# A change to a kernel

A Trainium2 kernel in raw Bass. Each change is traced through the code before it is run; then its result is given, and at the end why.

## The inputs

From the reference program:

~~~python
D_MODEL = 2048
BATCH = 1
SEQ = 256
DEPTH = 1
HEAD_DIM = 64
SCALE = HEAD_DIM ** -0.5
Q_BLOCK = 128
NORM_EPS = 1e-6
NEG = -1e30
TINY = 1e-30
DIL_GROUPS = ((128, 1), (512, 4), (2048, 16))
N_DIL_GROUPS = 3
A_HEADS = 8
A_WIDTH = A_HEADS * HEAD_DIM
B_HEADS = 16
B_KV_GROUPS = 2
B_HEADS_PER_GROUP = B_HEADS // B_KV_GROUPS
CMP_LEN = 32
CMP_STRIDE = 16
CMP_HIDDEN = 256
SEL_LEN = 64
SEL_TOPK = 16
SEL_LOCAL = 2
FORCED_SCORE = 1e6
WIN = 512
B_WIDTH = B_HEADS * HEAD_DIM
C_HEADS = 8
C_VDIM = 2 * HEAD_DIM
C_WIDTH = C_HEADS * C_VDIM
N_BUCKETS = 32
BIAS_MAX_DIST = 2048
N_BIAS_A = N_DIL_GROUPS * A_HEADS
N_BIAS_HEADS = N_BIAS_A + B_HEADS + C_HEADS
D_FF = 4 * D_MODEL
N_BRANCHES = 3
IN_SPLITS = (
    3 * N_DIL_GROUPS * A_HEADS * HEAD_DIM,
    B_HEADS * HEAD_DIM,
    6 * B_KV_GROUPS * HEAD_DIM,
    3 * B_HEADS,
    C_HEADS * 2 * HEAD_DIM,
    C_HEADS * 2 * HEAD_DIM,
    C_HEADS * C_VDIM,
    N_BRANCHES * D_MODEL,
)
IN_COLS = sum(IN_SPLITS)
def setup_inputs(seed: int = 0) -> dict:
    key = jax.random.key(seed)
    ks = jax.random.split(key, 24)
    f32 = jnp.float32
    L = DEPTH
    def w(k, shape, fan_in):
        return jax.random.normal(k, shape, f32) * fan_in ** -0.5
    def gain(k, shape):
        return 1.0 + 0.02 * jax.random.normal(k, shape, f32)
    return {
        "x": jax.random.normal(ks[0], (BATCH, SEQ, D_MODEL), f32),
        "rel_bias": 0.2 * jax.random.normal(ks[1], (N_BUCKETS, N_BIAS_HEADS), f32),
        "w_in": w(ks[2], (L, D_MODEL, IN_COLS), D_MODEL),
        "cmp_k_pos": 0.2 * jax.random.normal(ks[3], (L, CMP_LEN, HEAD_DIM), f32),
        "cmp_v_pos": 0.2 * jax.random.normal(ks[4], (L, CMP_LEN, HEAD_DIM), f32),
        "cmp_k_w1": w(ks[5], (L, CMP_LEN * HEAD_DIM, CMP_HIDDEN), CMP_LEN * HEAD_DIM),
        "cmp_k_w2": w(ks[6], (L, CMP_HIDDEN, HEAD_DIM), CMP_HIDDEN),
        "cmp_v_w1": w(ks[7], (L, CMP_LEN * HEAD_DIM, CMP_HIDDEN), CMP_LEN * HEAD_DIM),
        "cmp_v_w2": w(ks[8], (L, CMP_HIDDEN, HEAD_DIM), CMP_HIDDEN),
        "diff_lambda": 0.1 * jax.random.normal(ks[9], (L, 4, HEAD_DIM), f32),
        "diff_norm": gain(ks[10], (L, C_VDIM)),
        "w_branch_a": w(ks[11], (L, A_WIDTH, D_MODEL), A_WIDTH),
        "w_branch_b": w(ks[12], (L, B_WIDTH, D_MODEL), B_WIDTH),
        "w_branch_c": w(ks[13], (L, C_WIDTH, D_MODEL), C_WIDTH),
        "w_out": w(ks[14], (L, D_MODEL, D_MODEL), D_MODEL),
        "norm_mix_pre": gain(ks[15], (L, D_MODEL)),
        "norm_mix_post": gain(ks[16], (L, D_MODEL)),
        "norm_mlp_pre": gain(ks[17], (L, D_MODEL)),
        "norm_mlp_post": gain(ks[18], (L, D_MODEL)),
        "w_up": w(ks[19], (L, D_MODEL, D_FF), D_MODEL),
        "w_down": w(ks[20], (L, D_FF, D_MODEL), D_FF),
    }
def setup_inputs(seed=0):
    import zlib
    import numpy as np
    out = dict(_drawn_inputs(seed))
    spreads = {}
    factors = {'cmp_k_pos': 78.403,
     'diff_lambda': 3.712,
     'diff_norm': 3.6,
     'norm_mix_post': 10.626,
     'norm_mlp_pre': 36.152,
     'norm_mlp_post': 60.346,
     'cmp_v_pos': 2.842}
    for name, (base, spread) in spreads.items():
        noise = np.random.default_rng([zlib.crc32(name.encode()), seed]).standard_normal(out[name].shape)
        drawn = base * np.exp(spread * noise) if base else spread * noise
        out[name] = jnp.asarray(drawn.astype(out[name].dtype))
    for name, factor in factors.items():
        out[name] = (out[name] * factor).astype(out[name].dtype)
    return out
~~~

## The kernel

This version passes the check below. Parts that the changes do not touch are left out, as marked.

~~~python
import math
from collections import namedtuple
from contextlib import ExitStack
import concourse.bass as bass
from concourse import mybir
from concourse.alu_op_type import AluOpType as ALU
F32 = mybir.dt.float32
F32R = mybir.dt.float32r
ACT = mybir.ActivationFunctionType
AX = mybir.AxisListType.X
P = 128
D = 2048
# ... lines 13 to 16 left out
W = 512
UR = 2
RING = 4
LEAD = 3
# ... lines 21 to 27 left out
A_Q, A_K, A_V = 0, 1536, 3072
# ... lines 29 to 31 left out
B_LAST = 304
CH = KC // UR
ORDER = [("qk_a", 6, CH), ("v_a", 3, CH), ("q_b", 2, CH), ("kv_b", 2, CH), ("qk_c", 4, CH), ("v_c", 2, CH),
         ("gate", 12, CH), ("branch", 4, 10), ("out", 4, CH),
         ("up0", 8, CH), ("down0", 4, 16), ("up1", 8, CH), ("down1", 4, 16)]
U0, C0 = {}, {}
_u = _c0 = 0
for _n, _c, _k in ORDER:
    U0[_n], C0[_n] = _u, _c0
# ... lines 41 to 102 left out
class Pos:
    def __init__(self, k, per=0, i=0):
        self.k, self.per, self.i = k, per, i
    def __add__(self, n):
        return Pos(self.k + n, self.per, self.i)
    def count(self, n=0):
        if isinstance(self.i, int):
            return self.k + n + self.per * self.i
        return self.i * self.per + (self.k + n)
    def loads(self):
        r = 16 * (self.k // RING + 1)
        if isinstance(self.i, int):
            return r + 16 * (self.per // RING) * self.i
        return self.i * (16 * (self.per // RING)) + r
# ... lines 117 to 119 left out
def trunk(nc, x, rel_bias, w_in, cmp_k_pos, cmp_v_pos, cmp_k_w1, cmp_k_w2, cmp_v_w1, cmp_v_w2, diff_lambda,
# ... lines 121 to 127 left out
    def sem(name):
        if name not in sems:
            sems[name] = ctx.enter_context(nc.semaphore(name))
        return sems[name]
# ... lines 132 to 175 left out
    raw = put("ring", "raw", [P, RING, UR, W])
    w_hi = put("ring", "w_hi", [P, RING, UR, W], F32R)
    w_lo = put("ring", "w_lo", [P, RING, UR, W], F32R)
# ... lines 179 to 190 left out
    x_in = put("u", "x_in", [P, 2, D], at=0)
# ... lines 192 to 235 left out
    w_in_v = w_in.rearrange("l (c p) n -> p (l c) n", p=P)
# ... lines 237 to 244 left out
    QUERIES = {"a": q_a, "b": q_b, "c": q_c}
    KEYS = {"a": k_a, "b": k_b, "c": k_c}
    def value(p, s, d):
        pr = PAIRS[p]
        if pr.kind == "a":
            col = 512 * (p % 3) + 64 * (2 * (p // 3) + d)
            return v_a[:, s, col:col + 64]
        if pr.kind == "b":
            h, br = divmod(p - NA, 2)
            return v_b[:, s, br, 64 * (h // 4):64 * (h // 4) + 64]
        return v_c[:, s, P * (p - NAB):P * (p - NAB) + P]
    def row_part(t):
        return slice(0, P) if t == 0 else slice(P, 3 * P)
    block = ctx.enter_context(nc.Block())
    @block.sync
    def _(sp):
        def load(u, slot, view, kc, col, cols=W):
            wait(sp, sem("lo_ready"), u.count(1 - RING))
            sp.dma_start(raw[:, slot, :, 0:cols], view[:, kc:kc + UR, bass.ds(col, cols)]).then_inc(
                sem(f"raw_loaded{slot}"), 16)
# ... lines 265 to 283 stand in the diff
        with sp.Fori(0, 3) as i:
            chunk(Pos(U0["v_a"], CH, i), w_in_v, 0, CH, i * W + A_V)
        for c in range(2):
            chunk(Pos(U0["q_b"] + CH * c), w_in_v, 0, CH, B_Q + W * c)
        chunk(Pos(U0["kv_b"]), w_in_v, 0, CH, B_KV)
        chunk(Pos(U0["kv_b"] + CH), w_in_v, 0, CH, B_KV + W, B_LAST)
        with sp.Fori(0, 2) as i:
            chunk(Pos(U0["qk_c"], 2 * CH, i), w_in_v, 0, CH, i * W + C_Q)
            chunk(Pos(U0["qk_c"] + CH, 2 * CH, i), w_in_v, 0, CH, i * W + C_K)
        with sp.Fori(0, 2) as i:
            chunk(Pos(U0["v_c"], CH, i), w_in_v, 0, CH, i * W + C_V)
        def store_gates(c):
            sp.wait_ge(sem("evac_s"), Pos(S0["gate"] + 2, 2, c).count())
            sp.dma_start(gate_dram[:, bass.ds(c, 1), :].rearrange("p a n -> p (a n)"),
                         stage[:, 0, :, :].rearrange("p t n -> p (t n)")).then_inc(sem("gates_stored"), 16)
        for c in range(2):
            chunk(Pos(U0["gate"] + CH * c), w_in_v, 0, CH, M_G + W * c)
        with sp.Fori(2, 12) as i:
            chunk(Pos(U0["gate"], CH, i), w_in_v, 0, STORE_AT, i * W + M_G)
            store_gates(i - 2)
            chunk(Pos(U0["gate"] + STORE_AT, CH, i), w_in_v, UR * STORE_AT, CH - STORE_AT, i * W + M_G, s0=STORE_AT)
        def load_gates(n, b):
            sp.wait_ge(sem("gates_stored"), 16 * (4 * b + n + 1))
            wait(sp, sem("merge_done"), n - 1)
            sp.dma_start(gates_in[:, n % 2, b, :, :].rearrange("p t n -> p (t n)"), gate_dram[:, 4 * b + n, :]
                         ).then_inc(sem(f"gates_loaded{n % 2}_{b}"), 16)
        for n in range(4):
            gates_at = {4: [(0, 2)] if n else [], 6: [] if n else [(0, 2)], 7: [(1, 0)], 9: [(1, 1)]}
            for b in range(3):
                for j in range(BR_UNITS[b]):
                    before = sum(BR_UNITS[:b]) + j
                    chunk(Pos(U0["branch"] + 10 * n + before), w_br_v[b], UR * j, 1, W * n, s0=(10 * n + before) % RING)
                    if n == 0 and before == 2:
                        store_gates(10)
                    if n == 0 and before == 3:
                        sp.wait_ge(sem("o_split_lo"), 10)
# ... lines 320 to 326 left out
                            load_gates(n + ahead, branch)
        with sp.Fori(0, 4) as i:
            chunk(Pos(U0["out"], CH, i), w_out_v, 0, CH, i * W)
        def up(h, i):
            for c in range(2):
                chunk(Pos(U0[f"up{h}"] + CH * c, 2 * CH, i), w_up_v, 0, CH, i * (2 * W) + (h * DFF // 2 + W * c))
        def down(h, i):
            chunk(Pos(U0[f"down{h}"], 16, i), w_down_v, 32 * h, 16, i * W)
        for h in range(2):
            with sp.Fori(0, 4) as i:
                up(h, i)
            with sp.Fori(0, 4) as i:
                down(h, i)
        stores = 0
        for t in range(2):
            for lo, hi in RESULT_COLS[t]:
                stores += 1
                sp.wait_ge(sem("result_ready"), stores)
                sp.dma_start(out[0, t * P:(t + 1) * P, lo:hi], mid[:, t, lo:hi]).then_inc(sem("stored"), 16)
# ... lines 346 to 352 stand in the diff
        load(dmask[:, :], distance_mask)
        load(rel[:, :], rel_bias)
        load(bmask[:, :, :], block_mask)
        load(lam_rows[:, :, :], bass.AP(diff_lambda.tensor, 0, [[0, P], [HD, 4], [1, HD]]))
        load(c_gain[:, :], bass.AP(diff_norm.tensor, 0, [[1, P], [1, 1]]))
        pool.wait_ge(sem("table_ready"), 1)
        pool.dma_start(bias_table, table[:, :]).then_inc(sem("table_stored"), 16)
        pool.memset(blocks_t[:, :, :, 2 * NCMP:32], 0.0).then_inc(sem("blocks_zero"), 1)
        pool.wait_ge(sem("blocks_zero"), 1)
        pool.wait_ge(sem("table_stored"), 16)
        for p, pr in enumerate(PAIRS):
            for d in range(2):
                m = 2 * p + d
                wait(pool, sem("logits_ready"), m - 3)
                pool.dma_start(bias[:, m % 4, :], hankel[pr.row + pr.row_step * d]).then_inc(
                    sem(f"bias_loaded{m % 4}"), 16)
        def load_w1(v, i, slot):
            dst, src = ((w1k, cmp_k_w1), (w1v, cmp_v_w1))[v]
            pool.wait_ge(sem("unit_used"), XS + slot)
# ... lines 372 to 402 left out
    def _(pe):
        def unit(u, slot, hi, lo, kc, pair, cols=W, first=False, last=False, free=None):
            pe.wait_ge(sem("lo_ready"), u.count(1))
            for t in range(2):
# ... lines 407 to 409 left out
                acc = ps[:, 2 * pair + t, 0:cols]
                for k in range(UR):
                    tok = slice(t * P, (t + 1) * P)
                    a, b = first and k == 0, last and k == UR - 1
                    pe.matmul(acc, hi[:, kc + k, tok], w_hi[:, slot, k, 0:cols], start=a, stop=False)
                    pe.matmul(acc, hi[:, kc + k, tok], w_lo[:, slot, k, 0:cols], start=False, stop=False)
                    mm = pe.matmul(acc, lo[:, kc + k, tok], w_hi[:, slot, k, 0:cols], start=False, stop=b)
# ... lines 417 to 419 left out
        def chunk(u, n, hi, lo, kc, pair, cols=W, s0=0, between=(), free=None, before_last=None, ends=True):
            for j in range(n):
                if before_last and j == n - 2:
                    before_last()
                unit(u + j, (s0 + j) % RING, hi, lo, kc + UR * j, pair, cols, j == 0, ends and j == n - 1,
                     free if j == 0 else None)
                if j == 1:
                    for f in between:
                        f()
        def half_pass(u, n, hi, lo, kc, t, first=0, before=None, free=()):
            for name, value in free:
                wait(pe, sem(name), value)
            tok = slice(t * P, (t + 1) * P)
            for j in range(first, n):
# ... lines 434 to 436 left out
                slot, c = (u + j).k % RING, kc + UR * j
                for k in range(UR):
                    a, b = j == 0 and k == 0, j == n - 1 and k == UR - 1
                    pe.matmul(ps[:, t, :], hi[:, c + k, tok], w_hi[:, slot, k, :], start=a, stop=False)
                    pe.matmul(ps[:, t, :], hi[:, c + k, tok], w_lo[:, slot, k, :], start=False, stop=False)
                    mm = pe.matmul(ps[:, t, :], lo[:, c + k, tok], w_hi[:, slot, k, :], start=False, stop=b)
# ... lines 443 to 456 left out
        def first_chunk(k, u, src, ready, free, also=None):
            def pair(g):
                ready(g)
                wait(pe, sem(f"h_lo{k}"), 2 * (g - 3))
                for c in range(2):
                    for t in range(2):
                        kc = 2 * g + c
                        tr = pe.transpose(ps[:, 2 + g % 4, 256 * c + P * t:256 * c + P * t + P],
                                          src[:, t, kc * P:(kc + 1) * P], ident[:, :])
                tr.then_inc(sem(f"h_t{k}"), 1)
            warm(14)
            norm_transpose()
            pair(0)
            pair(1)
            warm(10)
            first_unit(free)
            for j in range(CH):
                if j > 0:
                    pe.wait_ge(sem(f"h_lo{k}"), 2 * j + 2)
                    unit(u + j, j % RING, h_hi, h_lo, UR * j, 0, W, False, j == CH - 1)
                if j + 2 < CH:
                    pair(j + 2)
                if also and j in also:
                    also[j]()
            pe.wait_ge(sem(f"h_lo{k}"), 2 * CH)
# ... lines 482 to 487 left out
        def columns_transpose():
# ... lines 489 to 491 left out
        def first_unit(free):
            tokens = [slice(0, P), slice(P, SEQ)]
            pe.wait_ge(sem("hi_ready"), 1)
            pe.wait_ge(sem("h_hi0"), 2)
            for t, tok in enumerate(tokens):
                for k in range(UR):
                    pe.matmul(ps[:, t, :], h_hi[:, k, tok], w_hi[:, 0, k, :], start=k == 0, stop=False)
            pe.wait_ge(sem("h_lo0"), 2)
            for t, tok in enumerate(tokens):
                for k in range(UR):
                    pe.matmul(ps[:, t, :], h_lo[:, k, tok], w_hi[:, 0, k, :], start=False, stop=False)
            pe.wait_ge(sem("lo_ready"), 1)
            for t, tok in enumerate(tokens):
                for k in range(UR):
                    mm = pe.matmul(ps[:, t, :], h_hi[:, k, tok], w_lo[:, 0, k, :], start=False, stop=False)
            mm.then_inc(sem("unit_used"), 1)
        pe.wait_ge(sem("ident_loaded"), 16)
        def bias_table_product():
            pe.wait_ge(sem("const_loaded"), 16 * 6)
            pe.matmul(ps[0:48, 6, :], rel[:, :], onehot[:, :], start=True, stop=True).then_inc(sem("table_mm"), 1)
        def stage_tiles(slot):
            return lambda q, h: stage[:, slot, h, q * P:(q + 1) * P]
        def pair_free(name, n, i=0):
            per = 2 if name.startswith("qk") else 1
            return [[("evac_v", Pos(V0[name] + n, per, i).count())], [("evac_s", Pos(S0[name] + n, per, i).count())]]
        def tiles_out(t, slot, name, n, per=0, i=0):
            e, es = Pos(V0[name] + n, per, i), Pos(S0[name] + n, per, i)
            return lambda: transposed(t, stage_tiles(slot), [("evac_v", e.count()), ("evac_s", es.count())])
        def qk(name, i, between):
# ... lines 521 to 528 stand in the diff
        with pe.Fori(1, 3) as i:
            qk("qk_a", i, [tiles_out(Pos(T0["qk_a"] - 1, 2, i), 1, "qk_a", 0, 2, i)])
        def taken(c, t):
            if c < 10:
                return ("evac_s", S0["q_b"] + c + 1) if t else ("evac_v", V0["q_b"] + c + 1)
            return "evac_s", S0["gate"] + 2 * (c - 10) + 1 + t
        def slot_half(n, t):
            c, s = divmod(n, CH)
            cols = B_LAST if c == 3 else W
            pe.wait_ge(sem("lo_ready"), XS + n + 1)
            if s == 0:
                if c == -3:
                    name, value = taken(-5, t)
                    pe.wait_ge(sem(name), value)
                elif t:
                    name, value = taken(c - 1, 0)
                    pe.wait_ge(sem(name), value)
                elif c == -2:
                    pe.wait_ge(sem("tevac_v"), 6)
# ... lines 548 to 551 left out
            acc, tok, slot = ps[:, slot_bank(c, t), 0:cols], slice(t * P, (t + 1) * P), n % RING
            for k in range(UR):
                kc = UR * s + k
                pe.matmul(acc, h_hi[:, kc, tok], w_hi[:, slot, k, 0:cols], start=kc == 0, stop=False)
                pe.matmul(acc, h_hi[:, kc, tok], w_lo[:, slot, k, 0:cols], start=False, stop=False)
                mm = pe.matmul(acc, h_lo[:, kc, tok], w_hi[:, slot, k, 0:cols], start=False, stop=kc == KC - 1)
# ... lines 558 to 585 left out
        def scores(p):
# ... lines 587 to 592 left out
            half = [slice(0, 64), slice(64, 128)]
# ... lines 594 to 634 left out
        def compress_first(v):
# ... lines 636 to 640 left out
            for c in range(KC):
                strip = slice(32 * (c % 4), 32 * (c % 4) + 32)
# ... lines 643 to 721 left out
        for n in range(4):
            for b in range(3):
# ... lines 724 to 728 left out
                chunk(Pos(U0["branch"] + 10 * n + before), BR_UNITS[b], o_hi, o_lo, BR_KC[b], BR_PAIR[b],
                      s0=(10 * n + before) % RING, between=between,
                      free=[[("evac_v", V0["branch"] + 2 * (3 * n + b - 3) + 1 + h if n else 0),
                             ("evac_s", S0["branch"] if n == 0 and b == 1 else 0)] for h in range(2)])
        def plain(name, i, n, hi, lo, between=(), before_last=None):
# ... lines 734 to 741 left out
            chunk(Pos(U0[name], n, i), n, hi, lo, 0, i if name == "out" else 0, free=free, between=between,
# ... lines 743 to 748 left out
        def mid_pair(n):
            halves, g = ([n // 4], n % 4) if n < 8 else ([0, 1], n - 4)
            for t in halves:
                name, value = MID_READY[t, g // 2]
                pe.wait_ge(sem(name), value)
            wait(pe, sem("h_lo2"), 2 * (n - 3))
            for c in range(2):
                for t in halves:
                    kc = 2 * g + c
                    tr = pe.transpose(ps[:, 2 + g % 4, 256 * c + P * t:256 * c + P * t + P],
                                      mid[:, t, kc * P:(kc + 1) * P], ident[:, :])
            tr.then_inc(sem("h_t2"), 1)
        u3 = Pos(U0["out"] + 3 * CH)
        chunk(u3, 4, h_hi, h_lo, 0, 0, free=[[("evac_v", V0["out"] + 1 + t)] for t in range(2)], ends=False)
        half_pass(u3, CH, h_hi, h_lo, 0, 0, 4)
        half_pass(u3, CH, h_hi, h_lo, 0, 1, 4, {7: lambda: [mid_pair(0), mid_pair(1)]})
        def up_first():
            u = Pos(U0["up0"])
            for t in range(2):
                for j in range(4):
                    pe.wait_ge(sem("h_lo2"), 2 * (4 * t + j) + 2)
                    pe.wait_ge(sem("lo_ready"), (u + j).count(1))
                    for k in range(UR):
                        kc, tok = UR * j + k, slice(t * P, (t + 1) * P)
# ... lines 773 to 777 left out
                    for n in ({0: [2], 1: [3], 2: [4, 5]}, {0: [6], 1: [7], 2: [8], 3: [9]})[t].get(j, ()):
                        mid_pair(n)
            for j in range(4, CH):
                pe.wait_ge(sem("h_lo2"), 2 * (j + 4) + 2)
                unit(u + j, j % RING, h_hi, h_lo, UR * j, 3, W, False, j == CH - 1)
                if j + 2 < CH:
                    mid_pair(j + 6)
# ... lines 785 to 808 left out
        chunk(u3, 12, u_hi, u_lo, 0, 0, free=[[("evac_v", V0["down1"] + 5 + t)] for t in range(2)], ends=False)
# ... lines 810 to 813 left out
    def _(act):
        def split(u, slot):
            if isinstance(u.count(), int) and u.count() >= UNITS:
                return
            act.wait_ge(sem(f"raw_loaded{slot}"), u.loads())
            wait(act, sem("unit_used"), u.count(1 - RING))
            act.activation(w_hi[:, slot, :, :], raw[:, slot, :, :], ACT.Copy).then_inc(sem("hi_ready"), 1)
        def chunk(u, n, s0=0, after=None, early=None):
            for j in range(n):
                if early and j == n - 1:
                    early()
                split(u + (j + LEAD), (s0 + j + LEAD) % RING)
                for f in (after or {}).get(j, ()):
                    f()
# ... lines 828 to 838 left out
            act.activation(dst, ps[:, T_BANK:T_BANK + 2, :].rearrange("p b (a n) -> p (b a) n", a=2), ACT.Copy,
                           scale=scale).then_inc(sem("tevac_s"), 1)
        def square(k, t, b, src):
            return act.activation(squares[:, :], src, ACT.Square, accum_out=ssq_parts[:, k, t, b])
        def root_step(k):
            act.wait_ge(sem(f"rstd_steps{k}"), 2)
            act.activation(root[:, k, :], mean[:, k, :], ACT.Sqrt).then_inc(sem(f"root{k}"), 1)
        def first_chunk(k, u, src, ready):
            def pair(g):
                act.wait_ge(sem(f"h_t{k}"), g + 1)
                for c in range(2):
                    kc = 2 * g + c
                    act.activation(h_hi[:, kc, :], ps[:, 2 + g % 4, 256 * c:256 * c + 256], ACT.Copy,
                                   scale=columns[:, 8 * k + kc:8 * k + kc + 1]).then_inc(sem(f"h_hi{k}"), 1)
            act.wait_ge(sem("columns_ready"), 1)
            for g in range(2):
                pair(g)
            if k == 0:
                split(Pos(0), 0)
# ... lines 858 to 866 stand in the diff
                square(k, t, slice(b, b + 1), src[:, t, W * b:W * b + W]).then_inc(sem(f"squared{k}"), 1)
            root_step(k)
        act.dma_start(rows64[0:16, :], norm_mix_pre.rearrange("l (c p) -> (l c) p", p=P)).then_inc(
            sem("norm_loaded"), 16)
        for dst, src in ((rows64[16:32, :], norm_mlp_pre.rearrange("l (c p) -> (l c) p", p=P)),
                         (rows64[32:48, :], cmp_k_pos.rearrange("l (c a) d -> (l c) (a d)", a=2)),
                         (rows64[48:64, :], cmp_v_pos.rearrange("l (c a) d -> (l c) (a d)", a=2))):
# ... lines 874 to 880 stand in the diff
            return {2: [lambda: t_out(t, dst[:, bass.ds(first + 2, 2), :])]}
        def qk(name, i, q_dst, k_dst, after):
            u = Pos(U0[name], 2 * CH, i)
            if after is not FIRST:
                chunk(u, CH, after=after)
            copy_out(stage[:, 0, 1, :], 0, (u.count(CH), 1), rstd_q[:, 1:2])
            chunk(u + CH, CH, after=tiles(Pos(T0[name], 2, i), q_dst, i * 4))
            copy_out(stage[:, 1, 1, :], 1, (u.count(2 * CH), 1), rstd_s)
        qk("qk_a", 0, q_a, k_a, FIRST)
        act.wait_ge(sem("lam_steps"), 2)
        act.activation(lam2[:, 2:4], lam2[:, 0:2], ACT.Exp).then_inc(sem("lam_exp"), 1)
        with act.Fori(1, 3) as i:
            qk("qk_a", i, q_a, k_a, tiles(Pos(T0["qk_a"] - 1, 2, i), k_a, i * 4 - 4))
        def evacuate(c):
            act.wait_ge(sem("unit_used"), XS + CH * (c + 1))
            scale = rstd_q[:, 1:2] if c in (0, 1, 4, 6) else rstd_s
            cols = B_LAST if c == 3 else W
            if c >= 8:
                act.wait_ge(sem("pv_done"), NA)
            dst = stage[:, c % 2, 1, 0:cols]
# ... lines 901 to 904 left out
            act.activation(dst, ps[:, slot_bank(c, 1), 0:cols], ACT.Copy, scale=scale).then_inc(sem("evac_s"), 1)
# ... lines 906 to 998 left out
        for n in SLOTS:
# ... lines 1000 to 1002 left out
            split(Pos(XS + n + LEAD), (s + LEAD) % RING)
# ... lines 1004 to 1019 left out
        for n in range(4):
            chunk(Pos(U0["branch"] + 10 * n), 10, s0=(10 * n) % RING, after={5: [] if n == 0 else [
# ... lines 1022 to 1043 left out
        def out_squares(t):
# ... lines 1045 to 1049 left out
            square(1, t, slice(3, 4), ps[:, t, :]).then_inc(sem("evac_s"), 1)
        def half_root(k, t, steps):
            act.wait_ge(sem(f"rstd_steps{k}"), steps)
            act.activation(root[:, k, t:t + 1], mean[:, k, t:t + 1], ACT.Sqrt).then_inc(sem(f"root{k}"), 1)
        def mid_pair(n):
            halves, g = (slice(P * (n // 4), P * (n // 4) + P), n % 4) if n < 8 else (slice(0, SEQ), n - 4)
            act.wait_ge(sem("h_t2"), n + 1)
            for c in range(2):
                kc = 2 * g + c
                act.activation(h_hi[:, kc, halves], ps[:, 2 + g % 4, 256 * c + halves.start:256 * c + halves.stop],
                               ACT.Copy, scale=columns[:, 16 + kc:17 + kc]).then_inc(sem("h_hi2"), 1)
        def mid_square(n):
            t, b = MID_ORDER[n]
            name, value = MID_READY[t, b]
            act.wait_ge(sem(name), value)
            wait(act, sem("squared2"), n)
            square(2, t, slice(b, b + 1), mid[:, t, W * b:W * b + W]).then_inc(sem("squared2"), 1)
        u3, u4 = Pos(U0["out"] + 3 * CH), Pos(U0["up0"])
        for j in range(5):
            split(u3 + (j + LEAD), (j + LEAD) % RING)
        out_squares(0)
        half_root(1, 0, 2)
        split(u4, 0)
        split(u4 + 1, 1)
        mid_pair(0)
# ... lines 1075 to 1093 stand in the diff
        def up(name, i, h):
            u, t = Pos(U0[name], 2 * CH, i), Pos(T0[name], 2, i)
            def relu(c):
                act.wait_ge(sem("half_done"), Pos(C0[name] + c + 1, 2, i).count())
                bank = 6 if name == "up0" and isinstance(i, int) and c == 0 else 2 * c
                act.activation(up_stage[:, c, 0, :], ps[:, bank, :], ACT.Relu, scale=rstd[:, 2, 0:1]).then_inc(sem("evac_s"), 1)
                act.wait_ge(sem("unit_used"), (u + CH * (c + 1)).count())
                act.activation(up_stage[:, c, 1, :], ps[:, bank + 1, :], ACT.Relu, scale=rstd[:, 2, 1:2]).then_inc(sem("evac_s"), 1)
            if not (name == "up0" and isinstance(i, int)):
                chunk(u, CH, after={2: [lambda: t_split(t + (-1), u_hi[:, bass.ds(i * 8 - 4, 4), :])]}
                      if not isinstance(i, int) else None)
            relu(0)
            chunk(u + CH, CH, after={2: [lambda: t_split(t, u_hi[:, bass.ds(i * 8, 4), :])]})
            relu(1)
        def down(h, i):
            u = Pos(U0[f"down{h}"], 16, i)
            chunk(u, 16, after={2: [lambda: t_split(Pos(T0[f"down{h}"] - 1), u_hi[:, 28:32, :])]}
                  if isinstance(i, int) and i == 0 else None)
            if h == 0:
                act.wait_ge(sem("unit_used"), u.count(16))
# ... lines 1114 to 1124 left out
        for j in range(13):
            split(u3 + (j + LEAD), (j + LEAD) % RING)
        for t in range(2):
            act.wait_ge(sem("evac_v"), V0["down1"] + 7 + t)
            act.wait_ge(sem("evac_s"), S0["down1"] + 6 + t)
            square(3, t, slice(3, 4), y[:, t, 3 * W:4 * W]).then_inc(sem("evac_s"), 1)
# ... lines 1131 to 1133 left out
    def _(dve):
        def split(u, slot):
            if isinstance(u.count(), int) and u.count() >= UNITS:
                return
            dve.wait_ge(sem("hi_ready"), u.count(1))
            wait(dve, sem("unit_used"), u.count(1 - RING))
            dve.tensor_tensor(w_lo[:, slot, :, :], raw[:, slot, :, :], w_hi[:, slot, :, :].bitcast(F32),
                              ALU.subtract).then_inc(sem("lo_ready"), 1)
        def chunk(u, n, s0=0, after=None, early=None):
            for j in range(n):
                if early and j == n - 1:
                    early()
                split(u + (j + LEAD), (s0 + j + LEAD) % RING)
                for f in (after or {}).get(j, ()):
                    f()
# ... lines 1149 to 1158 left out
        def t_split(t, dst, hi):
            dve.wait_ge(sem("tevac_s"), t.count(1))
            dve.tensor_tensor(dst, ps[:, T_BANK:T_BANK + 2, :].rearrange("p b (a n) -> p (b a) n", a=2),
                              hi.bitcast(F32), ALU.subtract).then_inc(sem("tevac_v"), 1)
        def t_split_half(t, dst, hi):
            dve.wait_ge(sem("tevac_s"), t.count(1))
            dve.scalar_tensor_tensor(dst, ps[:, T_BANK:T_BANK + 2, :].rearrange("p b (a n) -> p (b a) n", a=2), 0.5,
                                     hi.bitcast(F32), ALU.mult, ALU.subtract).then_inc(sem("tevac_v"), 1)
# ... lines 1167 to 1180 left out
            a, b, c, n = inv[:, k, :], newton[:, k, :], rstd[:, k, :], mean[:, k, :]
            chain(f"rstd_steps{k}", [
                lambda: dve.reciprocal(a, root[:, k, :]),
                lambda: dve.tensor_tensor(b, a, a, ALU.mult),
                lambda: dve.tensor_tensor(b, b, n, ALU.mult),
                lambda: dve.tensor_scalar(b, b, -0.5, 1.5, ALU.mult, ALU.add),
                lambda: dve.tensor_tensor(c, a, b, ALU.mult)])
        def first_chunk(k, u, also):
            def pair(g):
                dve.wait_ge(sem(f"h_hi{k}"), 2 * g + 2)
                for c in range(2):
                    kc = 2 * g + c
                    dve.scalar_tensor_tensor(h_lo[:, kc, :], ps[:, 2 + g % 4, 256 * c:256 * c + 256],
                                             columns[:, 8 * k + kc:8 * k + kc + 1], h_hi[:, kc, :].bitcast(F32),
                                             ALU.mult, ALU.subtract).then_inc(sem(f"h_lo{k}"), 1)
            for g in range(2):
                pair(g)
            if k == 0:
                split(Pos(0), 0)
# ... lines 1200 to 1210 stand in the diff
        dve.tensor_copy(columns[:, 0:16], ps[:, 7, 0:16]).then_inc(sem("columns_ready"), 1)
        dve.wait_ge(sem("columns_ready"), 1)
        def other_columns():
            dve.wait_ge(sem("columns_t"), 2)
            dve.tensor_copy(columns[:, 16:64], ps[:, 7, 16:64]).then_inc(sem("columns_ready"), 1)
# ... lines 1216 to 1222 stand in the diff
            dve.tensor_tensor_reduce(lam_prod[:, n, :], lam_rows[:, 2 * n, :], lam_rows[:, 2 * n + 1, :], 1.0, 0.0,
                                     ALU.mult, ALU.add, lam2[:, n:n + 1]).then_inc(sem("lam_steps"), 1)
        dve.wait_ge(sem("rstd_ready0"), 2)
        rstd_v = rstd[:, 0, 0:1]
        def tiles(t, dst, first):
            return {2: [lambda: t_out(t, dst[:, bass.ds(first, 2), :])]}
        def qk(name, i, q_dst, k_dst, after):
            u = Pos(U0[name], 2 * CH, i)
            c = Pos(C0[name], 2, i)
            if after is not FIRST:
                chunk(u, CH, after=after)
            copy_out(stage[:, 0, 0, :], 0, c.count(1), rstd_q[:, 0:1])
            chunk(u + CH, CH, after=tiles(Pos(T0[name], 2, i), q_dst, i * 4))
            copy_out(stage[:, 1, 0, :], 1, c.count(2), rstd_v)
        qk("qk_a", 0, q_a, k_a, FIRST)
        dve.wait_ge(sem("lam_exp"), 1)
        dve.scalar_tensor_tensor(neg_lam[:, :], lam2[:, 3:4], -LAM_INIT, lam2[:, 2:3], ALU.add, ALU.subtract).then_inc(
            sem("neg_lam"), 1)
        with dve.Fori(1, 3) as i:
            qk("qk_a", i, q_a, k_a, tiles(Pos(T0["qk_a"] - 1, 2, i), k_a, i * 4 - 4))
        def evacuate(c):
            dve.wait_ge(sem("half_done"), C0["q_b"] + c + 1)
            scale = rstd_q[:, 0:1] if c in (0, 1, 4, 6) else rstd_v
            cols = B_LAST if c == 3 else W
            if c >= 8:
                dve.wait_ge(sem("pv_done"), NA)
            dst = stage[:, c % 2, 0, 0:cols]
# ... lines 1250 to 1253 left out
            dve.tensor_scalar(dst, ps[:, slot_bank(c, 0), 0:cols], scale, None, ALU.mult).then_inc(sem("evac_v"), 1)
# ... lines 1255 to 1260 left out
        def double(slot, cols, first, halves=(0, 1)):
            for h in halves:
                for a in range(2):
                    last = dve.tensor_copy(dup[:, h, first:first + cols // HD, a, :],
                                           stage[:, slot, h, 0:cols].rearrange("p (q n) -> p q n", n=HD)
                                           if first != 4 else
                                           stage[:, slot, h, 256:256 + cols].rearrange("p (q n) -> p q n", n=HD))
# ... lines 1268 to 1291 left out
        def block_part(n):
# ... lines 1293 to 1295 left out
            half = slice(64 * par, 64 * par + 64)
# ... lines 1297 to 1400 left out
        def compressed():
            dve.wait_ge(sem("compressed_mm"), 1)
            for q in range(4):
                part = slice(32 * q, 32 * q + 32)
                dve.tensor_scalar(vc_diag[part, :, q, :], ps[part, 3, 64:192].rearrange("p (g n) -> p g n", g=2), 0.5,
                                  None, ALU.mult)
            for a in range(2):
                part = slice(64 * a, 64 * a + 64)
# ... lines 1409 to 1471 left out
        for n in SLOTS:
# ... lines 1473 to 1475 left out
            split(Pos(XS + n + LEAD), (s + LEAD) % RING)
# ... lines 1477 to 1515 left out
        for n in range(4):
            u0 = U0["branch"] + 10 * n
            for b in range(3):
                before = sum(BR_UNITS[:b])
                for j in range(BR_UNITS[b]):
                    split(Pos(u0 + before + j + LEAD), (10 * n + before + j + LEAD) % RING)
# ... lines 1522 to 1536 left out
        def residual(k, b, ready):
            for t in range(2):
                cols = slice(W * b, W * b + W)
                dve.scalar_tensor_tensor(mid[:, t, cols], y[:, t, cols], rstd[:, k, t:t + 1], mid[:, t, cols],
                                         ALU.mult, ALU.add).then_inc(sem(ready), 1)
        def half_first(t):
            dve.wait_ge(sem("evac_s"), S0["up0"] - 1 + t)
            chain("rstd_steps1", [
                lambda: dve.tensor_reduce(ssq[:, 1, t:t + 1], ssq_parts[:, 1, t, :], AX, ALU.add),
                lambda: dve.tensor_scalar(mean[:, 1, t:t + 1], ssq[:, 1, t:t + 1], 1.0 / D, EPS, ALU.mult, ALU.add),
                lambda: dve.tensor_scalar(newton[:, 1, t:t + 1], mean[:, 1, t:t + 1], -0.5, None, ALU.mult)])
# ... lines 1548 to 1554 left out
        def last_gained(t):
            dve.wait_ge(sem("evac_s"), S0["up0"] - 1 + t)
            dve.tensor_tensor(y[:, t, 3 * W:4 * W], ps[:, t, :], gain_row[:, 3 * W:4 * W], ALU.mult).then_inc(
                sem("evac_v"), 1)
        def mid_part(t, b):
            dve.wait_ge(sem("evac_v"), V0["up0"] - 1 + t if b == 3 else V0["up0"] - 2)
            cols = slice(W * b, W * b + W)
            dve.scalar_tensor_tensor(mid[:, t, cols], y[:, t, cols], rstd[:, 1, t:t + 1], mid[:, t, cols],
                                     ALU.mult, ALU.add).then_inc(sem("mid_ready"), 1)
        def mid_pair(n):
            halves, g = (slice(P * (n // 4), P * (n // 4) + P), n % 4) if n < 8 else (slice(0, SEQ), n - 4)
            dve.wait_ge(sem("h_hi2"), 2 * n + 2)
            for c in range(2):
                kc = 2 * g + c
                dve.scalar_tensor_tensor(h_lo[:, kc, halves],
                                         ps[:, 2 + g % 4, 256 * c + halves.start:256 * c + halves.stop],
                                         columns[:, 16 + kc:17 + kc], h_hi[:, kc, halves].bitcast(F32),
                                         ALU.mult, ALU.subtract).then_inc(sem("h_lo2"), 1)
        u3, u4 = Pos(U0["out"] + 3 * CH), Pos(U0["up0"])
        for j in range(5):
            split(u3 + (j + LEAD), (j + LEAD) % RING)
        dve.wait_ge(sem("x_again"), 32)
        half_first(0)
# ... lines 1578 to 1588 stand in the diff
        split(u4 + 3, 3)
        mid_pair(3)
        mid_pair(4)
        mid_pair(5)
# ... lines 1593 to 1607 stand in the diff
            u, t, es = Pos(U0[name], 2 * CH, i), Pos(T0[name], 2, i), Pos(S0[name], 4, i)
            def square(c):
                dve.wait_ge(sem("evac_s"), es.count(2 * c + 2))
                dve.tensor_tensor(up_stage[:, c, :, :], up_stage[:, c, :, :], up_stage[:, c, :, :], ALU.mult).then_inc(
                    sem("evac_v"), 1)
            def group(t, first):
                return {2: [lambda: t_split(t, u_lo[:, bass.ds(first, 4), :], u_hi[:, bass.ds(first, 4), :])]}
            if not (name == "up0" and isinstance(i, int)):
                chunk(u, CH, after=None if isinstance(i, int) else group(t + (-1), i * 8 - 4))
            square(0)
            chunk(u + CH, CH, after=group(t, i * 8))
            square(1)
        def gained(i):
            dve.wait_ge(sem("evac_s"), Pos(S0["down1"] + 2, 2, i).count())
            part = y[:, :, bass.ds(i * W, W)]
            dve.tensor_tensor(part, part, gain_row[:, bass.ds(i * W, W)].rearrange("p (a n) -> p a n", a=1)
                              .to_broadcast([P, 2, W]), ALU.mult).then_inc(sem("gained"), 1)
        def down(h, i):
            u = Pos(U0[f"down{h}"], 16, i)
# ... lines 1627 to 1654 left out
        for j in range(13):
            split(u3 + (j + LEAD), (j + LEAD) % RING)
# ... lines 1657 to 1659 left out
        for t in range(2):
# ... lines 1661 to 1680 left out
            for lo, hi in RESULT_COLS[t]:
                src = y[:, t, lo:hi] if lo < 3 * W else last_y[:, t, lo - 3 * W:hi - 3 * W]
                dve.scalar_tensor_tensor(mid[:, t, lo:hi], src, c, mid[:, t, lo:hi], ALU.mult, ALU.add).then_inc(
# ... lines 1684 to 1720 left out
~~~

## The check

Each version is built for the chip and then run in the instruction-level simulator with its race detector on. The run must end, and the outputs must be finite and agree with the reference within bounds. A version can fail by a data race, a semaphore race, a deadlock, NaN or inf, wrong values, a read of memory that it has not written, or a refusal by the build. The simulator fills memory that was never written with NaN and refuses most reads of bytes that still belong to an earlier tile. The race detector takes semaphore waits and drains, with what follows from them, as order. Queue order serves between TensorE's matmuls and transposes, except in the row-tile case below; on another engine it does not order a compute instruction's write after an earlier compute instruction's read, whatever the distance. It also counts as data races, when nothing orders them, two engines on one PSUM bank and 32-partition quadrant, reads included; two matmuls from different row tiles of one tiling mode into one bank and quadrant; and two Pool instructions in which different Q7 cores both read or both write the same 16 partitions, the cores being counted from each operand's start partition. A wait on an engine's compute instruction covers its earlier compute instructions. Most reads of SBUF or PSUM bytes last written under another tensor's name are refused, padding included.

## Change 1, to the kernel above

~~~diff
--- before.py
+++ after.py
@@ -265,19 +265,24 @@
         def chunk(u, view, kc, n, col, cols=W, s0=0):
             for j in range(n):
                 load(u + j, (s0 + j) % RING, view, kc + UR * j, col, cols)
-        def load_x(b):
-            sp.dma_start(x_in[:, :, W * b:W * b + W], x[0].rearrange("(t p) n -> p t n", p=P)[:, :, W * b:W * b + W]
-                         ).then_inc(sem(f"x_loaded{b}"), 16)
+        def load_x(b, lo=0, hi=W):
+            cols = slice(W * b + lo, W * b + hi)
+            sp.dma_start(x_in[:, :, cols], x[0].rearrange("(t p) n -> p t n", p=P)[:, :, cols]).then_inc(
+                sem(f"x_loaded{b}"), 16)
         def qk_a(i):
             chunk(Pos(U0["qk_a"], 2 * CH, i), w_in_v, 0, CH, i * W + A_Q)
             chunk(Pos(U0["qk_a"] + CH, 2 * CH, i), w_in_v, 0, CH, i * W + A_K)
         sp.dma_start(ident[:, :], identity).then_inc(sem("ident_loaded"), 16)
-        for b in range(2):
-            load_x(b)
-            chunk(Pos(U0["qk_a"] + 2 * b), w_in_v, 2 * UR * b, 2, A_Q, s0=2 * b)
+        load_x(0, 0, W // 2)
+        chunk(Pos(U0["qk_a"]), w_in_v, 0, 1, A_Q)
+        load_x(0, W // 2, W)
+        chunk(Pos(U0["qk_a"] + 1), w_in_v, UR, 1, A_Q, s0=1)
+        load_x(1)
+        chunk(Pos(U0["qk_a"] + 2), w_in_v, 2 * UR, 2, A_Q, s0=2)
         load_x(2)
+        chunk(Pos(U0["qk_a"] + 4), w_in_v, 4 * UR, 2, A_Q)
         load_x(3)
-        chunk(Pos(U0["qk_a"] + 4), w_in_v, 4 * UR, 4, A_Q)
+        chunk(Pos(U0["qk_a"] + 6), w_in_v, 6 * UR, 2, A_Q, s0=2)
         chunk(Pos(U0["qk_a"] + CH), w_in_v, 0, CH, A_K)
         with sp.Fori(1, 3) as i:
             qk_a(i)
@@ -346,7 +351,7 @@
         sp.wait_ge(sem("stored"), stores * 16)
     @block.gpsimd
     def _(pool):
-        pool.wait_ge(sem("raw_loaded1"), 16)
+        pool.wait_ge(sem("raw_loaded0"), 32)
         def load(dst, src, name="const_loaded"):
             pool.dma_start(dst, src).then_inc(sem(name), 16)
         load(onehot[:, :], bucket_onehot)
@@ -521,8 +526,8 @@
             chunk(Pos(U0[name], 2 * CH, i), CH, h_hi, h_lo, 0, 0, between=between, free=pair_free(name, -1, i))
             chunk(Pos(U0[name] + CH, 2 * CH, i), CH, h_hi, h_lo, 0, 1, free=pair_free(name, 0, i),
                   between=[tiles_out(Pos(T0[name], 2, i), 0, name, 1, 2, i)])
-        first_chunk(0, Pos(U0["qk_a"]), x_in, lambda g: pe.wait_ge(sem(f"x_loaded{g // 2}"), 16), None,
-                    {2: columns_transpose, 3: bias_table_product})
+        first_chunk(0, Pos(U0["qk_a"]), x_in, lambda g: pe.wait_ge(sem(f"x_loaded{g // 2}"), 32 if g == 1 else 16), None,
+                    {2: columns_transpose, 5: bias_table_product})
         pe.wait_ge(sem("table_ready"), 1)
         pe.wait_ge(sem("columns_ready"), 1)
         chunk(Pos(U0["qk_a"] + CH), CH, h_hi, h_lo, 0, 1, between=[tiles_out(Pos(T0["qk_a"]), 0, "qk_a", 1)])
@@ -858,9 +863,9 @@
                 split(Pos(1), 1)
                 split(Pos(2), 2)
             for j in range(CH):
-                split(u + (j + LEAD), (j + LEAD) % RING)
                 if j + 2 < CH:
                     pair(j + 2)
+                split(u + (j + LEAD), (j + LEAD) % RING)
                 t, b = j % 2, j // 2
                 ready(b)
                 wait(act, sem(f"squared{k}"), j)
@@ -874,7 +879,7 @@
             act.dma_start(dst, src).then_inc(sem("columns_loaded"), 16)
         act.wait_ge(sem("ident_loaded"), 16)
         act.activation(root[:, 1, :], ident[:, 0:2], ACT.Sqrt).then_inc(sem("root_table"), 1)
-        first_chunk(0, Pos(U0["qk_a"]), x_in, lambda b: act.wait_ge(sem(f"x_loaded{b}"), 16))
+        first_chunk(0, Pos(U0["qk_a"]), x_in, lambda b: act.wait_ge(sem(f"x_loaded{b}"), 16 if b else 32))
         act.wait_ge(sem("rstd_ready0"), 2)
         rstd_s = rstd[:, 0, 1:2]
         def tiles(t, dst, first):
@@ -1075,19 +1080,31 @@
         mid_pair(1)
         split(u4 + 2, 2)
         out_squares(1)
+        half_root(1, 1, 8)
         mid_pair(2)
         split(u4 + 3, 3)
-        half_root(1, 1, 8)
         mid_pair(3)
         mid_square(0)
         mid_pair(4)
         mid_pair(5)
         mid_square(1)
-        for j in range(4, CH + LEAD):
-            if j + 2 < 12:
-                mid_pair(j + 2)
+        mid_pair(6)
+        split(u4 + 4, 0)
+        mid_pair(7)
+        mid_square(2)
+        mid_pair(8)
+        split(u4 + 5, 1)
+        mid_square(3)
+        mid_pair(9)
+        split(u4 + 6, 2)
+        mid_square(4)
+        mid_pair(10)
+        split(u4 + 7, 3)
+        mid_square(5)
+        mid_pair(11)
+        for j in range(CH, CH + LEAD):
             split(u4 + j, j % RING)
-            if j - 2 < 8:
+            if j < 10:
                 mid_square(j - 2)
         root_step(2)
         act.wait_ge(sem("rstd_steps2"), 7)
@@ -1200,11 +1217,11 @@
                 split(Pos(1), 1)
                 split(Pos(2), 2)
             for j in range(CH):
-                split(u + (j + LEAD), (j + LEAD) % RING)
                 if j + 2 < CH:
                     if j in also:
                         also[j]()
                     pair(j + 2)
+                split(u + (j + LEAD), (j + LEAD) % RING)
             rstd_first(k, f"squared{k}", 8)
             rstd_second(k)
         dve.wait_ge(sem("columns_t"), 1)
@@ -1216,7 +1233,8 @@
         def make_table():
             dve.wait_ge(sem("table_mm"), 1)
             dve.tensor_tensor(table[:, :], ps[0:48, 6, :], dmask[:, :], ALU.add).then_inc(sem("table_ready"), 1)
-        first_chunk(0, Pos(U0["qk_a"]), {4: other_columns, 5: make_table})
+        first_chunk(0, Pos(U0["qk_a"]), {4: other_columns})
+        make_table()
         dve.tensor_scalar(rstd_q[:, :], rstd[:, 0, :], SCALE, None, ALU.mult).then_inc(sem("rstd_ready0"), 1)
         dve.tensor_scalar(rstd_half[:, :], rstd[:, 0, :], 0.5, None, ALU.mult).then_inc(sem("rstd_ready0"), 1)
         for n in range(2):
@@ -1578,11 +1596,11 @@
         half_second(0)
         mid_part(0, 0)
         split(u4, 0)
+        mid_pair(0)
         split(u4 + 1, 1)
-        mid_pair(0)
         mid_pair(1)
+        half_first(1)
         split(u4 + 2, 2)
-        half_first(1)
         mid_pair(2)
         half_second(1)
         mid_part(1, 0)
@@ -1593,15 +1611,22 @@
         mid_part(1, 1)
         mid_part(0, 2)
         mid_part(1, 2)
-        for j in range(4, CH + LEAD):
-            if j + 2 < 12:
-                mid_pair(j + 2)
+        last_gained(0)
+        mid_pair(6)
+        last_gained(1)
+        mid_pair(7)
+        split(u4 + 4, 0)
+        mid_pair(8)
+        mid_part(0, 3)
+        split(u4 + 5, 1)
+        mid_pair(9)
+        mid_part(1, 3)
+        split(u4 + 6, 2)
+        mid_pair(10)
+        split(u4 + 7, 3)
+        mid_pair(11)
+        for j in range(CH, CH + LEAD):
             split(u4 + j, j % RING)
-            if j < 6:
-                last_gained(j - 4)
-            if j == 6:
-                mid_part(0, 3)
-                mid_part(1, 3)
         rstd_first(2, "squared2", 8)
         rstd_second(2)
         def up(name, i):
~~~

### Trace

1. Hunks in order.
- SP: `load_x` takes a column range; block 0 of `x_in` now comes by two DMAs on `x_loaded0`; weight units 0 to 7 of `qk_a` are interleaved with `load_x(1)` to `load_x(3)`.
- Pool: the first wait becomes `raw_loaded0` at 32.
- PE: `ready(g)` is 32 for g = 1 and 16 otherwise; `bias_table_product` moves from j = 2+1 to 5 (PSUM bank 6, `table_mm`).
- ACT `first_chunk`: `pair(j + 2)` before `split(u + 3 + j)`; its `ready` is 32 for b = 0.
- ACT tail: `half_root(1, 1, 8)` earlier; the loop for units 4 to 7 unrolled with `mid_pair` 6 to 11 and `mid_square`.
- DVE `first_chunk`: the same swap; `make_table` moves behind it.
- DVE tail: `half_first(1)` ahead of `split(u4 + 2)`; `last_gained`, `mid_part(., 3)`, splits and pairs 6 to 11 unrolled.

2. Weight loads and slots. Units 0, 1, 2, 3 go to slots 0, 1, 2, 3 (s0 = 0, 1, 2), units 4, 5 to slots 0, 1, and units 6, 7 to 2, 3 with `s0=2`. The view offsets are kc = 0, 2, 4, 6, 8, 10, 12, 14, so each unit still gets its rows. `load` waits `u.count(1 - RING)`: unit 4 needs `lo_ready` 1 and unit 7 needs 4.
Can that stall `load_x(3)`? It sits behind units 4 and 5, which need `lo_ready` 2. DVE runs `split(Pos(0))` to `split(Pos(2))` after pairs 0 and 1, which use only block 0 of x. `load_x(1)` and `load_x(2)` carry no wait. No cycle there.

3. The `x_loaded0` counts. Writers: `load_x(0, 0, W // 2)` writes columns 0 to 255 and adds 16; `load_x(0, W // 2, W)` writes columns 256 to 511 and adds another 16 to the same semaphore. Readers: PE `pair(0)` waits 16 and transposes kc 0 and 1 (columns 0 to 255); PE `pair(1)` waits 32 and reads 256 to 511; ACT `ready(0)` waits 32 before squaring columns 0 to 511.
The 32 waits need both DMAs in full, so they are sound.

4. Is the wait at 16 sound? It needs the first DMA finished before the second can add anything. Between the two on SP stands only `chunk(Pos(U0["qk_a"]), ..., 1, A_Q)`, one load with `lo_ready` at 1 - RING, at most 0 from unit 0, and an increment on `raw_loaded0`. SP never waits on `x_loaded0`. So both x DMAs are in flight together.
The Trainium skill, on why a DMA adds 16, says each of the engines used posts its own +1 as its share lands, and that when two DMAs in flight share a semaphore a wait for the first one's count can pass on the second's early completions. It also says completion is not FIFO per issuing engine. With, say, 15 increments of the first DMA and 1 of the second, the value is 16 while a share of columns 0 to 255 is absent.

5. Does anything else close it? PE before `pair(0)` does `warm(14)` and `norm_transpose()`, whose bodies are partly left out. `norm_transpose` concerns the rows loaded by ACT on `norm_loaded`; no printed line there waits on x. The printed gate on `x_in` is `ready(0)`, that is `x_loaded0` at 16. Thus different increments can meet this wait. The previous code had one DMA per `x_loaded{b}`, where 16 was the whole count; the split removed that property.

6. Other shared semaphores. `const_loaded` is awaited only at 16 * 6, its total. `raw_loaded0` at 32 in Pool: unit 8's load waits `lo_ready` 5, which follows ACT's wait on `raw_loaded0` at 32 and DVE's split of unit 4, so the third 16 cannot begin before the first two are complete. That partial-count use is ordered, unlike step 4's.

7. The moved table. PE reaches j = 5 and waits `const_loaded` 96; Pool starts after unit 4 has landed, which PE's j = 5 does not feed. DVE's loop no longer waits `table_mm`; `make_table` runs after `rstd_second`. That needs `squared0` 8 from ACT, which needs `x_loaded3` and pairs, all independent of the table. Bank 6 is outside the pairs' banks 2 to 5. PE then waits `table_ready` 1, which DVE reaches. No deadlock.

8. The swap of pair and split, j = 0: ACT waits `h_t0` 3, which PE gives after `first_unit` and unit 0, needing `lo_ready` 1, already made. Middle j = 3: pair 5 follows unit 3, whose split ran at j = 0. Last, j = 5: pair 7 follows unit 5, split at j = 2. It holds.

9. The tail. `half_root(1, 1, 8)`: `half_first(0)` gives 3 steps; the body of `half_second` is left out, but DVE issues `half_first(1)` before its `mid_pair(2)`, so the count is not held behind ACT's later pair. `half_first(1)` needs `out_squares(1)`, which ACT issues earlier.
Pair 6: PE issues it after t = 1, j = 0, needing `h_lo2` 10, from pair 4. `split(u4 + 4)` needs unit u4 used, which that pass supplies. Pair 8 needs `h_lo2` 14, from DVE's `mid_pair(6)`. Unit u4 + 4 needs `h_lo2` 18 and its split; DVE issues both before `mid_pair(9)`. Pair 10 needs the b = 3 parts, placed before DVE's `mid_pair(10)`. Pair 11 follows unit u4 + 5, already split. Squares 0 to 5 plus 6 and 7 at j = 8, 9 make eight. `MID_ORDER` is left out; no cycle shows in the printed lines.

10. Weighing. The reorderings trace through without a cycle. The fault is the start: PE's `x_loaded0` wait at 16 while two unordered DMAs both increment it. The underlying read of columns 0 to 255 is then unordered too, but the semaphore rule is violated first and on every schedule. Forecast: a semaphore race on `x_loaded0`.

Verdict before the run: it fails with a semaphore race (chance of passing: 9 in 100).

### Result

The version failed with a semaphore race.

~~~text
SemaphoreRace: PE (I-1754) waits for semaphore $101 x_loaded0 >= 16, which can be met by SP (I-143) (incremented it to 16) and also by SP (I-145) (incremented it to 32): on hardware the wait may pass after either.
~~~

## Trying a fix

Step 4 found this fault: I-1754 is PE's `x_loaded0` wait at 16 in `pair(0)`, I-143 and I-145 the two half-block loads raising it to 16 and 32. Each half needs its own semaphore; ACT, which squares both halves, must wait for both. Chaining the loads would hold up SP.

~~~diff
--- before.py
+++ after.py
@@ -269,5 +269,5 @@
             cols = slice(W * b + lo, W * b + hi)
             sp.dma_start(x_in[:, :, cols], x[0].rearrange("(t p) n -> p t n", p=P)[:, :, cols]).then_inc(
-                sem(f"x_loaded{b}"), 16)
+                sem(f"x_loaded{4 if lo else b}"), 16)
         def qk_a(i):
             chunk(Pos(U0["qk_a"], 2 * CH, i), w_in_v, 0, CH, i * W + A_Q)
@@ -527,5 +527,5 @@
             chunk(Pos(U0[name] + CH, 2 * CH, i), CH, h_hi, h_lo, 0, 1, free=pair_free(name, 0, i),
                   between=[tiles_out(Pos(T0[name], 2, i), 0, name, 1, 2, i)])
-        first_chunk(0, Pos(U0["qk_a"]), x_in, lambda g: pe.wait_ge(sem(f"x_loaded{g // 2}"), 32 if g == 1 else 16), None,
+        first_chunk(0, Pos(U0["qk_a"]), x_in, lambda g: pe.wait_ge(sem(f"x_loaded{4 if g == 1 else g // 2}"), 16), None,
                     {2: columns_transpose, 5: bias_table_product})
         pe.wait_ge(sem("table_ready"), 1)
@@ -880,5 +880,6 @@
         act.wait_ge(sem("ident_loaded"), 16)
         act.activation(root[:, 1, :], ident[:, 0:2], ACT.Sqrt).then_inc(sem("root_table"), 1)
-        first_chunk(0, Pos(U0["qk_a"]), x_in, lambda b: act.wait_ge(sem(f"x_loaded{b}"), 16 if b else 32))
+        first_chunk(0, Pos(U0["qk_a"]), x_in,
+                    lambda b: [act.wait_ge(sem(f"x_loaded{s}"), 16) for s in ([b] if b else [0, 4])])
         act.wait_ge(sem("rstd_ready0"), 2)
         rstd_s = rstd[:, 0, 1:2]
~~~

Only the load with `lo` above 0 moves to `x_loaded4`, so each x semaphore has one DMA and 16 is its whole count. PE's `pair(1)` reads just the second half; ACT's block 0 waits for both. One more semaphore is used. Pool's `raw_loaded0` at 32 stays ordered, because unit 8's load follows `lo_ready` 5. The remaining risk is a fault in the reordered tail that the stop at the first wait hid; none shows in the printed lines. Chance of passing: 83 in 100.

The patched version passed the check.

The run confirms the cause and that the reorderings kept by the patch pass with it, though no run tested a hunk alone; the patched version was not run on a chip. The patch cures the fault and gives up no part of the change. The try's "must wait for both" is too strong: neither of ACT's two waits for block 0 adds order, since its `pair(0)` and `pair(1)` have already waited for `h_t0` at 1 and 2, which PE raises after its own waits on `x_loaded0` and `x_loaded4`.

## Why change 1 failed

The deciding rule stands behind the message: a wait for at least a count races with an increment that it did not count when that increment can help to meet it in place of one counted and is ordered neither after the wait nor after the increments counted. The Trainium skill's page on DMA states the ground, that the engines of a transfer post their increments independently. A chip could be harmed: PE's first transposes could read stale bytes of `x_in` (not run).

The trace in hindsight. Step 4 decided it, and step 3 rightly cleared the waits at 32, which is the total of the two.

Step 7 goes too far in calling `squared0` 8 independent of the table: ACT issues its eighth square after `split(u + 10)`, which waits `unit_used` 7, and PE issues unit 6 only after `bias_table_product` at j = 5. There is still no cycle, since that product waits only for `const_loaded`.

Step 5's account of `norm_transpose` and step 9's "which that pass supplies" rest on left-out lines, as does the 8 in `half_root(1, 1, 8)`. The patched version keeps the reorderings of steps 7 to 9 and Pool's wait of step 6, so under the checker the doubts of step 9 are settled, and the message itself settles step 5's; on a chip they are not run.

To carry over. When one DMA is split in two, give each part its own semaphore or wait only for the total, unless something orders the second DMA behind the wait or behind the first's full count. Then check that every reader of both parts is still ordered after both.
